# A change to a kernel

A Trainium2 kernel in raw Bass. Each change is traced through the code before it is run; then its result is given, and at the end why.

## The inputs

From the reference program:

~~~python
D_MODEL = 1024
BATCH = 1
SEQ = 256
DEPTH = 2
GRID_W = 64
CTX_LEN = 256
F_GROUPS = 4
F_GROUP_DIM = D_MODEL // 8
F_WIDTH = F_GROUPS * F_GROUP_DIM
HEAD_DIM = 64
N_HEADS = (D_MODEL // 2) // HEAD_DIM
N_KV_HEADS = N_HEADS // 4
GQ = N_HEADS // N_KV_HEADS
Q_WIDTH = N_HEADS * HEAD_DIM
KV_WIDTH = N_KV_HEADS * HEAD_DIM
KV_START = F_WIDTH + Q_WIDTH
MIX_IN = F_WIDTH + Q_WIDTH + 2 * KV_WIDTH
MIX_OUT = F_WIDTH + Q_WIDTH
Q_BLOCK = 128
ROPE_THETA = 10000.0
AXIS_ROT_DIM = HEAD_DIM // 2
ATTN_SCALE = HEAD_DIM ** -0.5
D_INNER = 2 * D_MODEL
SSM_HEAD_DIM = 64
N_SSM_HEADS = D_INNER // SSM_HEAD_DIM
N_GROUPS = 4
HEADS_PER_GROUP = N_SSM_HEADS // N_GROUPS
D_STATE = 128
D_CONV = 5
CONV_PAD = D_CONV // 2
CONV_DIM = D_INNER + 2 * N_GROUPS * D_STATE
SSM_IN = D_INNER + CONV_DIM + 2 * N_SSM_HEADS
CHUNK = 128
DT_MIN = 0.001
DT_MAX = 0.1
A_MIN = 1.0
A_MAX = 16.0
D_FF = 2816
N_EXPERTS = 8
TOP_K = 2
D_FF_EXPERT = 3584
N_EVEN = (DEPTH + 1) // 2
N_ODD = DEPTH // 2
~~~

The reference program's inputs, by name, type and shape:

~~~text
x: float32 [1, 256, 1024]
c: float32 [1, 1024]
ctx: float32 [1, 256, 1024]
c_ctx: float32 [1024]
ada_w: float32 [2, 1024, 6144]
ada_b: float32 [2, 6144]
norm_w: float32 [2, 4, 1024]
mix_in_w: float32 [1, 1024, 1280]
q_norm_w: float32 [1, 64]
k_norm_w: float32 [1, 64]
mix_out_w: float32 [1, 1024, 1024]
ffn_gu_w: float32 [1, 1024, 5632]
ffn_down_w: float32 [1, 2816, 1024]
ssm_in_w: float32 [1, 1024, 5184]
ssm_conv_w: float32 [1, 5, 3072]
ssm_conv_b: float32 [1, 3072]
ssm_dt_bias: float32 [1, 2, 32]
ssm_a_log: float32 [1, 2, 32]
ssm_d: float32 [1, 32]
ssm_norm_w: float32 [1, 2048]
ssm_out_w: float32 [1, 2048, 1024]
router_w: float32 [1, 1024, 8]
moe_gu_w: float32 [1, 8, 1024, 7168]
moe_down_w: float32 [1, 8, 3584, 1024]
~~~

## The kernel

This version passes the check below. Parts that the changes do not touch are left out, as marked.

~~~python
from contextlib import ExitStack
import numpy as np
import concourse.bass as bass
from concourse import mybir
P = 128
D_MODEL = 1024
SEQ = 256
CTX_LEN = 256
GRID_W = 64
F_GROUPS = 4
F_GROUP_DIM = D_MODEL // 8
F_WIDTH = F_GROUPS * F_GROUP_DIM
# ... lines 13 to 18 left out
D_INNER = 2 * D_MODEL
N_SSM_HEADS = 32
N_GROUPS = 4
HPG = 8
D_STATE = 128
D_CONV = 5
CONV_DIM = D_INNER + 2 * N_GROUPS * D_STATE
# ... lines 26 to 30 left out
KC = D_MODEL // P
LAT, CTX = (0, 1), (2, 3)
NBLK = 4
UNIT = 2048
PIECE = 1024
RAW = 6
SPL = 4
UCOL = 256
# ... lines 39 to 42 left out
U_MIXOUT = D_MODEL // UCOL
FFN_STEPS = D_FF // UCOL
FFN_CHUNKS = 2 * FFN_STEPS
# ... lines 46 to 49 left out
MOE_PIECES = 2 * MOE_UNITS
GROUP_UNITS = 5
S_MIXIN = 0
S_MIXOUT = S_MIXIN + U_MIXIN
# ... lines 54 to 60 stand in the diff
N_CONST = 784
V_ADAB, V_CONVB, V_NORM, V_SNORM, V_C, V_CC, V_CONVW = 0, 96, 120, 184, 200, 208, 216
N_COLS = 336
F32 = mybir.dt.float32
# ... lines 65 to 107 left out
def build(nc, A, out):
    es = ExitStack()
    with es:
        def sb(name, shape, dt=F32):
            return es.enter_context(nc.sbuf_tensor(name, shape, dt))
        def sem(name):
            return es.enter_context(nc.semaphore(name))
        bank = [es.enter_context(nc.psum_tensor(f"bank{i}", [P, 512], F32)) for i in range(8)]
        raw = sb("raw", [P, RAW, UNIT])
        hi = sb("hi", [P, SPL, PIECE], F32R)
        lo = sb("lo", [P, SPL, PIECE], F32R)
# ... lines 119 to 129 left out
        ss = sb("ss", [P, 32])
        rms = sb("rms", [P, 32])
        rstd = sb("rstd", [P, 32])
        epsc = sb("epsc", [P, 1])
        AR = 18592
        ar = sb("ar", [P, AR])
        xh = xh_t[:, :].rearrange("p (k n) -> p k n", k=KC)
        xl = xl_t[:, :].rearrange("p (k n) -> p k n", k=KC)
# ... lines 138 to 195 left out
        ptmp = m5.take(D_MODEL)
        pjunk = m5.take(D_MODEL)
# ... lines 198 to 204 left out
        gy = v3(s0.take(16 * SEQ), 16)
# ... lines 206 to 267 left out
        raw_landed = [sem(f"raw_landed{i}") for i in range(RAW)]
        hi_ready, lo_ready, piece_used = sem("hi_ready"), sem("lo_ready"), sem("piece_used")
        m_hi, m_lo, m_used = sem("m_hi"), sem("m_lo"), sem("m_used")
        ada_used, ada_part, ada_col, ada_done = (sem(n) for n in ("ada_used", "ada_part", "ada_col", "ada_done"))
        ld_x, ld_ctx, ld_con, ld_first, ld_vec, ld_qkw, ld_ssm, ld_rw = (
            sem(n) for n in ("ld_x", "ld_ctx", "ld_con", "ld_first", "ld_vec", "ld_qkw", "ld_ssm", "ld_rw"))
        zeroed, vec_t, vec_cols, sc_ready, eps_ready = (
            sem(n) for n in ("zeroed", "vec_t", "vec_cols", "sc_ready", "eps_ready"))
        mod_ready = sem("mod_ready")
        n_ss, n_rms, n_rstd, xn_ready, xt_done, xmod_done, xsplit_hi, xsplit_done = (
            sem(n) for n in ("n_ss", "n_rms", "n_rstd", "xn_ready", "xt_done", "xmod_done", "xsplit_hi", "xsplit_done"))
        lin_evac = sem("lin_evac")
        dft_t1, dft_t1s, dft_out, dft_hi, dft_lo = (sem(n) for n in ("dft_t1", "dft_t1s", "dft_out", "dft_hi", "dft_lo"))
        qk_v, qk_ss, qk_rms, qk_ready, qk_t, qk_tc = (
            sem(n) for n in ("qk_v", "qk_ss", "qk_rms", "qk_ready", "qk_t", "qk_tc"))
        at_s, at_m, at_mx, at_exp, at_r, at_nrm, at_t, at_pt, at_pv, at_oh, at_ol = (
            sem(n) for n in ("at_s", "at_m", "at_mx", "at_exp", "at_r", "at_nrm", "at_t", "at_pt", "at_pv", "at_oh", "at_ol"))
        grow_t, grow_ready = sem("grow_t"), sem("grow_ready")
        po_ss, po_rms, po_rstd, po_t, po_done = (sem(n) for n in ("po_ss", "po_rms", "po_rstd", "po_t", "po_done"))
        sil_done, h_done, ht_t, ht_hi, ht_lo, y_evac = (
            sem(n) for n in ("sil_done", "h_done", "ht_t", "ht_hi", "ht_lo", "y_evac"))
        f_hi, f_lo = sem("f_hi"), sem("f_lo")
        g_hi, first_hi = sem("g_hi"), sem("first_hi")
        dt_rows, dt_cols = sem("dt_rows"), sem("dt_cols")
        dt_v, dt_e, dt_a, dt_t, dt_x = (sem(n) for n in ("dt_v", "dt_e", "dt_a", "dt_t", "dt_x"))
        pr_first = sem("pr_first")
        pr_copy, cv_v, cv_acc, cv_out, tr_t, tr_copy, cb_t, cb_m = (
            sem(n) for n in ("pr_copy", "cv_v", "cv_acc", "cv_out", "tr_t", "tr_copy", "cb_t", "cb_m"))
        zs_done = sem("zs_done")
        xe_ready, st_t, st_v, st_done = (sem(n) for n in ("xe_ready", "st_t", "st_v", "st_done"))
        xdt_ready, bc_t, ce_exp, sg_ready, mt_exp, mt_ready, ce_ready, yy_t = (
            sem(n) for n in ("xdt_ready", "bc_t", "ce_exp", "sg_ready", "mt_exp", "mt_ready", "ce_ready", "yy_t"))
        gy_v, gy_done, gq_done, gn_t, gn_copy, gn_rms, gn_rstd, gf_v, gf_hi, gf_done = (
            sem(n) for n in ("gy_v", "gy_done", "gq_done", "gn_t", "gn_copy", "gn_rms", "gn_rstd", "gf_v", "gf_hi", "gf_done"))
        lg_t, rt_v, rt_e, rt_t, rt_done = (sem(n) for n in ("lg_t", "rt_v", "rt_e", "rt_t", "rt_done"))
        slot_ready, gat_t, gat_mod, gat_hi, gat_lo, gs_ready, gs_t, gT_ready, cmb_t, cmb_add = (
# ... lines 304 to 310 stand in the diff
        vstep, astep = sem("vstep"), sem("astep")
        ssg = [st1, st2, ssg2, sc[:, :, :].rearrange("p k n -> p (k n)")]
        def unit_of_split(s):
# ... lines 314 to 316 left out
        U_MOE = unit_of_split(S_MOE)
        def wcols(w, c0, n):
            return w.rearrange("(t p) n -> p t n", p=P)[:, :, c0:c0 + n]
        def slot(u):
            ffn_u, first_u, end_u = (unit_of_split(s) for s in (S_FFN, S_DT, S_SSMOUT))
            if u < ffn_u:
                return u % RAW
            if u < first_u:
                return (u - ffn_u) % FFN_SLOTS
            return (u - first_u) % (RAW // 2) if u < end_u else (u - end_u) % RAW
# ... lines 327 to 335 left out
        xblk = [xres[:, 0, :], xres[:, 1, :], xctx[:, 0, :], xctx[:, 1, :]]
# ... lines 337 to 342 left out
        POSTS = ([(0, b // 2, b) for b in range(4)] + [(1, b // 2, b) for b in range(4)] +
                 [(2, 0, b) for b in range(2)] + [(3, 0, b) for b in range(2)])
        GROWS = [(0, 0), (0, 1), (1, 0), (1, 1), (2, 0), (3, 0)]
        def grow_tile(r):
            return grow[r] if r < 4 else mgrow[r - 4]
# ... lines 348 to 351 left out
        def grow_of(n):
            return GROWS.index(POSTS[n][:2])
# ... lines 354 to 373 left out
        assert N_PAIRS == N_ADA - ADA_FIRST
# ... lines 375 to 379 left out
        CONV_X, CONV_B, CONV_C = range(4), 4, 5
        def unit_heads(g, q):
            d, hp = divmod(q, 4)
# ... lines 383 to 405 stand in the diff
        RT_N = 1
        def is_pair_unit(s):
            return S_GRP <= s < S_SSMOUT and ssd_order[s - S_GRP][0] == "bc"
# ... lines 409 to 411 left out
        for u in sorted(signals):
            total[slot(u)] += signals[u]
            landed[u] = total[slot(u)]
        PER_SLOT = 16 * (MOE_UNITS // RAW)
        def landed_moe(i, it):
            return total[slot(U_MOE + i)] + 16 * (i // RAW + 1) + it * PER_SLOT
        P_MOE = 2 * S_MOE
        P_GRP, P_SSMOUT = 2 * S_GRP, 2 * S_SSMOUT
        N_GRP = P_SSMOUT - P_GRP
        P_UP, P_DOWN = 2 * S_FFN, 2 * S_FFN + 4 * FFN_STEPS
        J_SLOTS, J_GATHER = 3, 5
        C_MOE, Y_MOE = FFN_CHUNKS, 8
        def wait_from(eng, s, n):
            if not isinstance(n, int) or n > 0:
                eng.wait_ge(s, n)
        def ffn_bank(j, i):
            return bank[4 * (j % 2) + i]
        block = es.enter_context(nc.Block())
        @block.sync
        def _(sp):
            owner = {}
            def free(u):
                if slot(u) in owner:
                    kind, n = owner[slot(u)]
                    if kind == "ada":
                        sp.wait_ge(ada_used, n + 1)
                    else:
                        sp.wait_ge(lo_ready, 2 * (n + 1))
            def load(u, kind, n, dst, src):
                free(u)
                sp.dma_start(dst, src).then_inc(raw_landed[slot(u)], 16)
# ... lines 443 to 450 left out
            def load_cols(s, w, c0, n=UCOL):
                u = unit_of_split(s)
                load(u, "split", s, rawv(u, 8)[:, :, 0:n], wcols(w, c0, n))
# ... lines 454 to 469 left out
            for j in range(FFN_STEPS):
                for i in range(2):
                    load_cols(S_FFN + 2 * j + i, gu, j * UCOL + i * D_FF)
            for i in range(2 * FFN_STEPS):
                s = S_FFN + 2 * FFN_STEPS + i
                u, r = unit_of_split(s), i % FFN_STEPS * UCOL
                load(u, "split", s, rawv(u, 2), dn[r:r + UCOL, :].rearrange("(t p) n -> p t n", p=P))
            w_in = A["ssm_in_w"][0]
# ... lines 478 to 483 stand in the diff
                if kind == "bc":
                    u = unit_of_split(s)
                    load(u, "split", s, rawv(u, 8)[:, :, 0:P], wcols(w_in, b0 + g * P, P))
# ... lines 487 to 493 stand in the diff
                                     (drow, A["ssm_d"][0])):
                        sp.dma_start(dst, src.partition_broadcast(P)).then_inc(ld_ssm, 16)
            for i in range(2 * U_MIXOUT):
                kq, half = SSM_OUT[i]
                if i == RAW // 2:
                    sp.wait_ge(yy_t, N_GROUPS * NQ)
                if i == RAW // 2 + 1:
                    sp.wait_ge(gn_t, N_GROUPS)
                u = unit_of_split(S_SSMOUT + i)
                load(u, "split", S_SSMOUT + i, rawv(u, 4),
# ... lines 504 to 506 left out
            def expert_weights(e, it, first, keep=False):
                gu = A["moe_gu_w"][0][bass.ds(e, 1)].rearrange("o k n -> (o k) n")
                dn = A["moe_down_w"][0][bass.ds(e, 1)].rearrange("o k n -> (o k) n")
                for i, (k, j, h) in enumerate(order_moe):
                    u = U_MOE + i
                    if keep and i == 2 * RAW:
                        sp.wait_ge(y_evac, Y_MOE + 2 * it)
                        sp.dma_start(moe_rows.rearrange("(e p) n -> e p n", p=P)[bass.ds(e - 1, 1)].rearrange("o p n -> (o p) n"),
                                     yexp).then_inc(rows_out, 16)
                    if first and i < RAW:
                        sp.wait_ge(lo_ready, 2 * (S_MOE + i - RAW + 1))
                    else:
                        sp.wait_ge(m_lo, it * MOE_PIECES + 2 * (i - RAW + 1))
                    if k == "d":
                        r = j * MCOL + h * (MCOL // 2)
                        sp.dma_start(rawv(u, 2), dn[r:r + MCOL // 2, :].rearrange("(t p) n -> p t n", p=P)
                                     ).then_inc(raw_landed[slot(u)], 16)
                    else:
                        c = j * MCOL + (D_FF_EXPERT if k == "u" else 0)
                        sp.dma_start(rawv(u, 4), wcols(gu[h * 4 * P:(h + 1) * 4 * P, :], c, MCOL)
                                     ).then_inc(raw_landed[slot(u)], 16)
# ... lines 528 to 542 left out
            for b in range(2):
                sp.wait_ge(po_done, 11 + b)
# ... lines 545 to 547 left out
        def _(pool):
            pool.memset(sc[:, :, :], 0.0).then_inc(zeroed, 1)
            pool.memset(epsc[:, :], EPS).then_inc(eps_ready, 1)
            def hi_grp(r):
                p = P_GRP + r
                u = unit_of_split(p // 2)
                if p % 2 == 0:
                    pool.wait_ge(raw_landed[slot(u)], landed[u])
                pool.wait_ge(piece_used, p - SPL + 1)
                pool.tensor_copy(hi[:, p % SPL, :], raw[:, slot(u), (p % 2) * PIECE:(p % 2 + 1) * PIECE]
                                 ).then_inc(g_hi, 1)
            for p in range(SPL):
                u = unit_of_split(p // 2)
# ... lines 561 to 572 stand in the diff
                    a = d * N_SSM_HEADS + g * HPG
                    pool.tensor_tensor(dst.rearrange("p (h q) -> p h q", h=HPG),
                                       xtok[g % 2][:, blk, :].rearrange("p (h q) -> p h q", h=HPG),
                                       scale[:, blk, a:a + HPG].unsqueeze(2).to_broadcast((P, HPG, 64)),
# ... lines 577 to 588 left out
                def ce_(q):
                    pool.wait_ge(ce_exp, g * NQ + q + 1)
                    pool.tensor_tensor(v3(ce[q % 2], 2), v3(ce[q % 2], 2),
                                       cT[g % 2].unsqueeze(1).to_broadcast((P, 2, 2 * P)), ALU.mult).then_inc(ce_ready, 1)
# ... lines 593 to 600 stand in the diff
                xdt_(0)
                ahead(0)
                xE_(2)
                pool.wait_ge(cv_out, 6 * (g + 1))
# ... lines 605 to 622 left out
            pool.wait_ge(po_done, 10)
# ... lines 624 to 631 left out
        def _(pe):
            mm = pe.matmul
# ... lines 634 to 638 left out
            def wpart(p, t, n, off=0, width=None):
                a = t * n + off
                return hi[:, p % SPL, a:a + (width or n)], lo[:, p % SPL, a:a + (width or n)]
# ... lines 642 to 664 left out
            def norm_t(n):
                pe.wait_ge(xn_ready, n + 1)
                if n >= 2:
                    pe.wait_ge(xmod_done, n - 1)
                for k in range(KC):
                    m = pe.transpose(norm_bank(n, k), xn_of(n)[:, k * P:(k + 1) * P], ident)
                m.then_inc(xt_done, 1)
# ... lines 672 to 821 left out
            def up(j, kind, n0, n1):
                for h in range(2):
                    p = P_UP + 4 * j + 2 * kind + h
                    pe.wait_ge(lo_ready, p + 1)
                    if h == 0 and j >= 2:
                        pe.wait_ge(h_done if kind else sil_done, 2 * j - 2)
                    for c in range(2):
                        o = ffn_bank(j, 2 * kind + c)[:, n0:n1]
                        for t in range(4):
                            k = 4 * h + t
                            w_hi, w_lo = wpart(p, t, UCOL, c * P, P)
# ... lines 833 to 835 left out
                    if n1 == 4 * P:
                        m.then_inc(piece_used, 1)
            def down(q):
                ps, i = divmod(q, FFN_CHUNKS)
                p = P_DOWN + q
                pe.wait_ge(lo_ready, p + 1)
                pe.wait_ge(f_lo, q + 1)
                if i == 0:
                    pe.wait_ge(h_done, FFN_CHUNKS - 2 + 2 * ps)
# ... lines 845 to 849 left out
                m.then_inc(piece_used, 1)
# ... lines 851 to 853 left out
            norm_t(7)
            up(0, 1, 0, 2 * P)
            pe.wait_ge(xsplit_done, 8)
# ... lines 857 to 861 left out
            for q in range(2 * FFN_CHUNKS):
                if q == FFN_CHUNKS + 7:
                    pe.wait_ge(y_evac, 4)
# ... lines 865 to 886 stand in the diff
            m.then_inc(dt_cols, 1)
            def proj(kind, g, i, h):
# ... lines 889 to 899 stand in the diff
                        k = 4 * h + t
                        w_hi, w_lo = wpart(p, t, UCOL, c * P, P)
                        mm(o, w_hi, xh[:, k, 0:w], start=(k == 0), stop=False)
                        mm(o, w_hi, xl[:, k, 0:w], start=False, stop=False)
                        m = mm(o, w_lo, xh[:, k, 0:w], start=False, stop=(k == KC - 1))
                    if c == 0 and h == 1:
                        m.then_inc(pr_first, 1)
                m.then_inc(piece_used, 1)
# ... lines 908 to 986 left out
            def ssm_out(i, h, blocks=LAT):
# ... lines 988 to 990 left out
                pe.wait_ge(lo_ready, p + 1)
                for b in blocks:
                    for t in range(2):
                        k = 4 * kq + 2 * h + t
                        m = tok3(out_bank(b, half)[:, :], xh16[:, k, b * P:(b + 1) * P],
                                 xl16[:, k, b * P:(b + 1) * P], *wpart(p, t, 512),
                                 first=(k == 0), last=(k == 15))
                if blocks[-1] == LAT[-1]:
                    m.then_inc(piece_used, 1)
                elif h == 1:
                    m.then_inc(so_half, 1)
            def project(g, k):
                if g == N_GROUPS:
# ... lines 1004 to 1010 stand in the diff
                if k < 4:
# ... lines 1012 to 1018 stand in the diff
                if k == 9:
                    cb(g)
            def scan(g, k):
# ... lines 1022 to 1024 left out
                elif k < NQ and k >= 2:
# ... lines 1026 to 1033 left out
            def late(g, k):
                if k == 2:
                    pe.wait_ge(gq_done, g + 1)
                    pe.wait_ge(tr_copy, min(5 * (g + 2), 5 * N_GROUPS))
# ... lines 1038 to 1050 left out
            pe.wait_ge(sg_ready, N_GROUPS * NQ)
            for i in range(2, 6):
# ... lines 1053 to 1056 left out
                if i == 4:
                    pe.wait_ge(gy_v, 4 * N_GROUPS)
                    pe.wait_ge(gn_copy, N_GROUPS)
# ... lines 1060 to 1065 left out
            def rows_t(b, half):
                pe.wait_ge(*((po_done, 9 + b) if half else (x_half, b + 1)))
# ... lines 1068 to 1083 left out
            for k in range(KC):
                m = mm(bank[1][:, 0:8], ada[:, 1, 24 + k, 0:1].to_broadcast((P, P)), rw[:, k, :],
                       start=(k == 0), stop=(k == KC - 1))
# ... lines 1087 to 1092 left out
            pe.wait_ge(rt_v, 1)
            mm(bank[1][:, 0:8], strict, mask[:, 0, :], start=True, stop=True)
            mm(bank[1][:, 8:16], strict, mask[:, 1, :], start=True, stop=False)
            mm(bank[1][:, 8:16], ones, mask[:, 0, :], start=False, stop=True).then_inc(rt_t, 1)
            mm(bank[5][:, 0:8], ones, mask[:, 0, :], start=True, stop=False)
            mm(bank[5][:, 0:8], ones, mask[:, 1, :], start=False, stop=True).then_inc(rt_cnt, 1)
            def mpiece(p, a):
                return hi[:, p % SPL, a:a + 512], lo[:, p % SPL, a:a + 512]
            def moe_swiglu(it, at_step):
                ud, cd, td = it * MOE_PIECES, C_MOE + it * MOE_STEPS, it * MOE_STEPS
                for j in range(MOE_STEPS + 2):
                    for kind in ("g", "u") if j < MOE_STEPS else ():
                        o = bank[4 if kind == "g" else 5][:, :]
                        for h in range(2):
                            p = 2 * pos_moe[(kind, j, h)]
# ... lines 1108 to 1111 left out
                            for t in range(4):
                                k = 4 * h + t
                                if t % 2 == 0:
                                    pe.wait_ge(m_lo, ud + p + t // 2 + 1)
# ... lines 1116 to 1127 left out
                    if j >= 2:
                        pe.wait_ge(ht_lo, td + j - 1)
                        if j == 2:
                            pe.wait_ge(y_evac, Y_MOE + 2 * it)
                        for h in range(2):
                            p = 2 * pos_moe[("d", j - 2, h)]
                            for t in range(2):
                                pe.wait_ge(m_lo, ud + p + t + 1)
# ... lines 1136 to 1196 left out
        def _(act):
# ... lines 1198 to 1207 left out
            def hi_piece(p):
                u = unit_of_split(p // 2)
                if p % 2 == 0:
                    act.wait_ge(raw_landed[slot(u)], landed[u])
                if p >= SPL:
                    act.wait_ge(piece_used, p - SPL + 1)
                A_(hi[:, p % SPL, :], raw[:, slot(u), (p % 2) * PIECE:(p % 2 + 1) * PIECE], ACT.Copy
                   ).then_inc(hi_ready, 1)
            def hi_to(n):
                while spl[0] < min(n, P_MOE):
                    if not P_GRP <= spl[0] < P_SSMOUT:
                        hi_piece(spl[0])
                    spl[0] += 1
            def hi_moe(p, it, first=False):
                u = slot(U_MOE + p // 2)
                if p % 2 == 0:
                    act.wait_ge(raw_landed[u], landed_moe(p // 2, it))
                if first and p < SPL:
                    act.wait_ge(piece_used, P_MOE - SPL + p + 1)
                else:
                    act.wait_ge(m_used, it * MOE_PIECES + p - SPL + 1)
                A_(hi[:, p % SPL, :], raw[:, u, (p % 2) * PIECE:(p % 2 + 1) * PIECE], ACT.Copy).then_inc(m_hi, 1)
            steps = [0]
            def own(ins):
                ins.then_inc(astep, 1)
                steps[0] += 1
                act.wait_ge(astep, steps[0])
            act.wait_ge(vec_cols, 3)
            act.wait_ge(zeroed, 1)
            A_(sc[:, :, 0], cols[:, V_C:V_C + KC], ACT.Silu).then_inc(sc_ready, 1)
            A_(sc[:, :, 1], cols[:, V_CC:V_CC + KC], ACT.Silu).then_inc(sc_ready, 1)
            def ada_copy(a):
# ... lines 1240 to 1242 left out
                A_(part, bank[6][:, 0:P], ACT.Copy).then_inc(ada_part, 1)
            def norm_a(n):
                if n < 4:
                    act.wait_ge(*((ld_x, 16) if n < 2 else (ld_ctx, 16)))
                else:
                    act.wait_ge(po_done, n - 3)
# ... lines 1249 to 1252 left out
                A_(xn_of(n), xblk[NORMS[n][2]], ACT.Square, accum_out=ss[:, n:n + 1]).then_inc(n_ss, 1)
                act.wait_ge(n_ss, n + 1)
                A_(rms[:, n:n + 1], ss[:, n:n + 1], ACT.Sqrt, scale=1.0 / D_MODEL, bias=epsc[:, 0:1]).then_inc(n_rms, 1)
            def norm_b(n):
# ... lines 1257 to 1259 left out
                if n >= 2:
                    act.wait_ge(xsplit_done, n - 1)
# ... lines 1262 to 1266 left out
            def post_a(n):
                A_(pjunk if n < 8 else mpjunk, post_src(n), ACT.Square, accum_out=ss[:, 14 + n:15 + n]).then_inc(po_ss, 1)
                act.wait_ge(po_ss, n + 1)
                A_(rms[:, 14 + n:15 + n], ss[:, 14 + n:15 + n], ACT.Sqrt, scale=1.0 / D_MODEL, bias=epsc[:, 0:1]
                   ).then_inc(po_rms, 1)
# ... lines 1272 to 1289 left out
            def stage_1(k, i):
# ... lines 1291 to 1300 left out
                else:
# ... lines 1302 to 1305 left out
                    A_(prob[i % 2][:, 0:nk * P], bank[i % 2][:, 0:nk * P], ACT.Exp, bias=nmx[:, i:i + 1], scale=AT_SCALE,
                       accum_out=rsum[:, i:i + 1]).then_inc(at_exp, 1)
# ... lines 1308 to 1375 left out
            def h_hi(q):
                act.wait_ge(h_done, q % FFN_CHUNKS + 1)
                if q >= 4:
                    act.wait_ge(piece_used, P_DOWN + q - 3)
                n0 = q // FFN_CHUNKS * 2 * P
                A_(fth[:, q % 4, :], hcol(q % FFN_CHUNKS)[:, n0:n0 + 2 * P], ACT.Copy).then_inc(f_hi, 1)
            def y_out(ps):
                act.wait_ge(piece_used, P_DOWN + (ps + 1) * FFN_CHUNKS)
                for half in range(2):
                    A_(y[:, 2 * ps, half * 512:(half + 1) * 512], bank[4 * (1 - ps) + half][:, :], ACT.Copy).then_inc(y_evac, 1)
            norm_b(6)
            norm_b(7)
            for j in range(FFN_STEPS):
# ... lines 1389 to 1391 left out
                act.wait_ge(piece_used, p + 2)
                for c in range(2):
                    if j >= 1:
                        act.wait_ge(h_done, 2 * j - 1 + c)
                    A_(sg[c], ffn_bank(j, c)[:, :], ACT.Silu).then_inc(sil_done, 1)
# ... lines 1397 to 1401 left out
            for q in range(2 * FFN_CHUNKS):
                hi_to(P_DOWN + q + 1 + SPL)
                if q + 4 < 2 * FFN_CHUNKS:
                    h_hi(q + 4)
                n = q - FFN_CHUNKS
                if n == -1:
                    y_out(0)
                if n in (1, 2):
                    act.wait_ge(y_evac, 4)
                    post_a(n + 3)
                if n in (4, 5):
# ... lines 1413 to 1431 stand in the diff
            A_(st2, st2, ACT.Exp, scale=-1.0).then_inc(dt_e, 1)
# ... lines 1433 to 1439 stand in the diff
                    act.wait_ge(zeroed, 3)
                if n >= 2:
                    act.wait_ge(cv_acc, n - 1)
# ... lines 1443 to 1446 left out
                src = bank[i % 2][:, 0:ns * SEQ]
                A_(cacc[n % 2][:, 0:ns * SEQ], src, ACT.Identity, scale=cols[:, a:a + 1],
                   bias=cols[:, V_CONVB + ch:V_CONVB + ch + 1])
                A_(cpad[n % 2][:, 0:ns, 2:2 + SEQ], v3(src, ns), ACT.Copy).then_inc(pr_copy, 1)
            def conv_out(g, i):
# ... lines 1452 to 1455 left out
                src = cacc[n % 2] if i != CONV_C else cacc[n % 2][:, 0:SEQ]
# ... lines 1457 to 1459 left out
                A_(dst, src, ACT.Silu).then_inc(cv_out, 1)
            def tok(g, i):
                act.wait_ge(tr_t, 5 * g + i + 1)
                dst = btok[g % 2][:, :, :] if i == CONV_B else xtok[g % 2][:, :, i * P:(i + 1) * P]
                A_(dst, v3(bank[5 - i % 2][:, :], NBLK), ACT.Copy).then_inc(tr_copy, 1)
            def zs(g, i):
# ... lines 1466 to 1478 stand in the diff
                    act.wait_ge(gn_copy, g + 1)
                    A_(ssg[g], ssg[g], ACT.Sqrt, scale=1.0 / 512, bias=epsc[:, 0:1]).then_inc(gn_rms, 1)
            def norm_hi(g):
                act.wait_ge(gf_v, 4 * (g + 1))
                A_(xh16[:, 4 * g:4 * g + 4, :], gy[:, 4 * g:4 * g + 4, :], ACT.Copy).then_inc(gf_hi, 1)
            def project(g, k):
                hi_to(used_by(g - 1, k) + SPL)
                if g == N_GROUPS:
# ... lines 1487 to 1490 left out
                    if k == 4:
                        act.wait_ge(piece_used, 2 * S_SSMOUT)
# ... lines 1493 to 1497 left out
                    return
                for i in {1: (0, 1), 3: (2, 3), 5: (4, 5), 8: (6, 7)}.get(k, ()):
                    if i >= 2:
# ... lines 1501 to 1507 stand in the diff
            def ce_(g, q):
                n = g * NQ + q
                act.wait_ge(bc_t, n + 1)
                if n >= 2:
                    act.wait_ge(yy_t, n - 1)
                A_(ce[q % 2], bank[2 + q % 2][:, :], ACT.Exp, scale=-1.0).then_inc(ce_exp, 1)
# ... lines 1514 to 1521 left out
            def state_out(g, d):
# ... lines 1523 to 1525 left out
                A_(hst[d][0], bank[4][:, :], ACT.Copy).then_inc(st_done, 1)
# ... lines 1527 to 1538 left out
            def late(g, k):
                x = xs[:, g % 2, :, :]
                if k == 1:
                    act.wait_ge(gy_done, g + 1)
                    A_(x, gy[:, 4 * g:4 * g + 4, :], ACT.Square).then_inc(gq_done, 1)
                if k == 3:
                    act.wait_ge(gn_t, g + 1)
                    A_(ssg[g], bank[5][:, 0:SEQ], ACT.Copy).then_inc(gn_copy, 1)
# ... lines 1547 to 1569 left out
            def out_square(b, half):
# ... lines 1571 to 1575 left out
                A_((mpjunk, yexp)[b][:, half * 512:(half + 1) * 512], out_bank(b, half)[:, :], ACT.Square,
                   accum_out=ss[:, c:c + 1]).then_inc(o_sq, 1)
# ... lines 1578 to 1656 left out
            def end_square(i, count):
                b, half = divmod(i, 2)
                act.wait_ge(cmb_add, count)
                A_((mt32, mt32b)[b][:, half * 512:(half + 1) * 512], yout[:, b, half * 512:(half + 1) * 512], ACT.Square,
                   accum_out=ss[:, 26 + i:27 + i]).then_inc(e_sq, 1)
            def end_rms(n):
                act.wait_ge(po_ss, n + 1)
                A_(rms[:, 14 + n:15 + n], ss[:, 14 + n:15 + n], ACT.Sqrt, scale=1.0 / D_MODEL, bias=epsc[:, 0:1]
                   ).then_inc(po_rms, 1)
# ... lines 1666 to 1690 left out
        def _(dve):
            TT, TS, STT = dve.tensor_tensor, dve.tensor_scalar, dve.scalar_tensor_tensor
            spl = [0]
            def lo_sub(p, u, h, done):
                TT(lo[:, p % SPL, :], raw[:, u, h * PIECE:(h + 1) * PIECE], hi[:, p % SPL, :].bitcast(F32), ALU.subtract
                   ).then_inc(done, 1)
            def lo_to(n):
                while spl[0] < min(n, P_MOE):
                    p = spl[0]
                    if P_GRP <= p < P_SSMOUT:
                        dve.wait_ge(g_hi, p - P_GRP + 1)
                    else:
                        dve.wait_ge(*((first_hi, p + 1) if p < SPL else
                                      (hi_ready, p + 1 - SPL - (N_GRP if p >= P_SSMOUT else 0))))
                    lo_sub(p, slot(unit_of_split(p // 2)), p % 2, lo_ready)
                    spl[0] += 1
            def lo_moe(p, it):
                dve.wait_ge(m_hi, it * MOE_PIECES + p + 1)
                lo_sub(p, slot(U_MOE + p // 2), p % 2, m_lo)
            steps = [0]
            def own(ins):
                ins.then_inc(vstep, 1)
                steps[0] += 1
                dve.wait_ge(vstep, steps[0])
            for i, (n, c) in enumerate(((96, V_NORM), (120, V_ADAB), (120, V_CONVW))):
                dve.wait_ge(vec_t, i + 1)
                dve.tensor_copy(cols[:, c:c + n], bank[5 + i][:, 0:n]).then_inc(vec_cols, 1)
            def ada_take(a):
                l, c = divmod(a, N_ADA // 2)
                dve.wait_ge(ada_col, a + 1)
                TT(ada[:, l, 4 * c:4 * c + 4, :], v3(bank[7][:, 0:8], 4),
                   cols[:, V_ADAB + l * 48 + 4 * c:V_ADAB + l * 48 + 4 * c + 4].unsqueeze(2).to_broadcast((P, 4, 2)),
                   ALU.add).then_inc(ada_done, 1)
# ... lines 1724 to 1726 left out
            def scale_cols(m):
                l, w = divmod(m, 2)
                STT(moda[:, m, :, :], ada[:, l, 24 * w + KC:24 * w + 2 * KC, :], 1.0, norm_w(l, 2 * w),
                    ALU.add, ALU.mult).then_inc(mod_ready, 1)
# ... lines 1731 to 1734 left out
            def norm_a(n):
                dve.wait_ge(n_rms, n + 1)
                dve.reciprocal(rstd[:, n:n + 1], rms[:, n:n + 1]).then_inc(n_rstd, 1)
                dve.wait_ge(n_rstd, n + 1)
                TS(xn_of(n), xblk[NORMS[n][2]], rstd[:, n:n + 1], None, ALU.mult).then_inc(xn_ready, 1)
            def norm_b(n):
                b = NORMS[n][2]
                dve.wait_ge(xmod_done, n + 1)
                dve.tensor_copy(xh[:, :, b * P:(b + 1) * P], v3(t32_of(n), KC)).then_inc(xsplit_hi, 1)
                dve.wait_ge(xsplit_hi, n + 1)
                TT(xl[:, :, b * P:(b + 1) * P], v3(t32_of(n), KC), xh[:, :, b * P:(b + 1) * P].bitcast(F32), ALU.subtract
                   ).then_inc(xsplit_done, 1)
            def post(n):
                m, s, b = POSTS[n]
                t = ptmp if n < 8 else mptmp
                dve.wait_ge(po_rms, n + 1)
                dve.reciprocal(rstd[:, 14 + n:15 + n], rms[:, 14 + n:15 + n]).then_inc(po_rstd, 1)
                dve.wait_ge(po_rstd, n + 1)
                dve.wait_ge(grow_ready, grow_of(n) + 1)
                STT(t, post_src(n), rstd[:, 14 + n:15 + n], grow_tile(grow_of(n)), ALU.mult, ALU.mult
                    ).then_inc(po_t, 1)
                dve.wait_ge(po_t, n + 1 if n < 8 else n - 1)
                TT(xblk[b], xblk[b], t, ALU.add).then_inc(po_done, 1)
# ... lines 1758 to 1890 left out
            def y_out(ps):
                dve.wait_ge(piece_used, P_DOWN + (ps + 1) * FFN_CHUNKS)
                for half in range(2):
                    dve.tensor_copy(y[:, 2 * ps + 1, half * 512:(half + 1) * 512], bank[4 * (1 - ps) + 2 + half][:, :]
                                    ).then_inc(y_evac, 1)
            norm_b(6)
            norm_b(7)
            for j in range(FFN_STEPS):
                p = P_UP + 4 * j
                for i in range(3):
                    lo_to(p + i + 1 + SPL)
                dve.wait_ge(piece_used, p + 4)
                for c in range(2):
                    dve.wait_ge(sil_done, 2 * j + c + 1)
                    TT(hcol(2 * j + c), sg[c], ffn_bank(j, 2 + c)[:, :], ALU.mult).then_inc(h_done, 1)
                lo_to(p + 4 + SPL)
                if j == FFN_STEPS - 3:
# ... lines 1908 to 1914 stand in the diff
                if n == -1:
                    y_out(0)
                if n in (2, 3):
                    post(n + 2)
                if n in (5, 6):
# ... lines 1920 to 1934 stand in the diff
               ).then_inc(dt_v, 1)
            dve.wait_ge(dt_v, 1)
            STT(st2, st1, -1.0, st1, ALU.mult, ALU.max).then_inc(dt_v, 1)
# ... lines 1938 to 1941 left out
            own(TS(st3, st2, 2.0, None, ALU.add))
            own(dve.reciprocal(st3, st3))
# ... lines 1944 to 1947 left out
            for k in range(7, 0, -1):
                own(STT(p_, p_, 1.0 / (2 * k + 1), st3, ALU.add, ALU.mult))
            own(STT(p_, p_, 1.0, st2, ALU.add, ALU.mult))
            own(TS(st1, st1, 0.0, None, ALU.max))
            d_ = dt_[:, :, :].rearrange("p b n -> p (b n)")
            own(STT(d_, p_, 2.0, st1, ALU.mult, ALU.add))
            STT(dta[:, :, :], dt_[:, :, :], 1.0, arow.unsqueeze(1).to_broadcast((P, NBLK, 64)), ALU.mult, ALU.mult
                ).then_inc(dt_a, 1)
            TT(selr, ident[:, 0:64], ident[:, 64:128], ALU.add).then_inc(dt_x, 1)
            def conv(g, i):
# ... lines 1958 to 1964 stand in the diff
                    return cpad[n % 2][:, 0:ns, t:t + SEQ], cols[:, a:a + 1]
                side = [t for t in range(D_CONV) if t != D_CONV // 2]
                for j, t in enumerate(side):
# ... lines 1968 to 1970 left out
                    STT(o, x, w, o, ALU.mult, ALU.add).then_inc(cv_v if t < D_CONV - 1 else cv_acc, 1)
            def norm_ab(g):
                dve.wait_ge(gn_rms, g + 1)
                dve.reciprocal(ssg[g], ssg[g]).then_inc(gn_rstd, 1)
# ... lines 1975 to 2131 left out
            def add(it, b):
# ... lines 2133 to 2254 left out
~~~

## The check

Each version is built for the chip and then run in the instruction-level simulator with its race detector on. The run must end, and the outputs must be finite and agree with the reference within bounds. A version can fail by a data race, a semaphore race, a deadlock, NaN or inf, wrong values, a read of memory that it has not written, or a refusal by the build. The simulator fills memory that was never written with NaN and refuses most reads of bytes that still belong to an earlier tile.

## Change 1, to the kernel above

~~~diff
--- before.py
+++ after.py
@@ -54,7 +54,7 @@
 S_FFN = S_MIXOUT + 2 * U_MIXOUT
 S_DT = S_FFN + 4 * FFN_STEPS
 S_GRP = S_DT + 1
-S_SSMOUT = S_GRP + N_GROUPS * GROUP_UNITS
+S_SSMOUT = S_GRP + N_GROUPS * GROUP_UNITS + 1
 S_MOE = S_SSMOUT + 2 * U_MIXOUT
 CAP = 128
 C_ID, C_ONE, C_TF, C_TB, C_ST, C_IO, C_I8, C_SEL = 0, 128, 256, 384, 512, 640, 768, 776
@@ -304,7 +304,7 @@
             sem(n) for n in ("slot_ready", "gat_t", "gat_mod", "gat_hi", "gat_lo", "gs_ready", "gs_t", "gT_ready", "cmb_t", "cmb_add"))
         rw_scaled, lg_const, rt_cnt = (sem(n) for n in ("rw_scaled", "lg_const", "rt_cnt"))
         so_half, o_sq, o_ev, ph_t, x_half = (sem(n) for n in ("so_half", "o_sq", "o_ev", "ph_t", "x_half"))
-        e_sq = sem("e_sq")
+        e_sq, y_sq = sem("e_sq"), sem("y_sq")
         rx_t, rx_act, rx_dve = (sem(n) for n in ("rx_t", "rx_act", "rx_dve"))
         stored = sem("stored")
         rows_out, row_ready, rows_in = sem("rows_out"), sem("row_ready"), sem("rows_in")
@@ -383,23 +383,28 @@
             return d, hp, d * N_SSM_HEADS + g * HPG + 2 * hp
         def state_of(d, b):
             return hst[d][b if d == 0 else 1 - b]
-        ssd_order = []
+        ssd_order = [("z", 0, 0), ("z", 0, 1), ("dt", 0, 0)]
+        U_DTC, PRE = 2, 6
         for g in range(N_GROUPS + 1):
             if g < N_GROUPS:
                 ssd_order += [("x", g, 0), ("x", g, 1), ("bc", g, 0)]
-            if g >= 1:
+            if g >= 2:
                 ssd_order += [("z", g - 1, 0), ("z", g - 1, 1)]
         ssd_at = {key: n for n, key in enumerate(ssd_order)}
-        assert len(ssd_order) == N_GROUPS * GROUP_UNITS
+        assert S_GRP + len(ssd_order) == S_SSMOUT
+        N_PROJ = len(ssd_order) - 1
+        def proj_no(u):
+            return u if u < U_DTC else u - 1
         def conv_unit(g, i):
             return ssd_at[("x", g, i // 2) if i < 4 else ("bc", g, 0)]
         SLOTS = 10
         def used_by(g, k):
-            if g < 0:
-                return 2 * S_GRP + min(k, 6)
+            base = 2 * S_GRP + PRE
+            if g < 1:
+                return base + 6 * (g + 1) + min(k, 6)
             if g < N_GROUPS - 1:
-                return 2 * S_GRP + 6 + 10 * g + k
-            return 2 * S_GRP + 6 + 10 * g + min(k, 4) + max(0, k - 6)
+                return base + 12 + 10 * (g - 1) + k
+            return base + 12 + 10 * (g - 1) + min(k, 4) + max(0, k - 6)
         LIN_MIXOUT = U_MIXIN * NBLK
         LIN_SSMOUT = LIN_MIXOUT + 2 * NBLK
         P_MIXOUT, N_MIXOUT = 2 * S_MIXOUT, 4 * U_MIXOUT
@@ -478,6 +483,9 @@
             x0, b0, c0 = D_INNER, 2 * D_INNER, 2 * D_INNER + N_GROUPS * D_STATE
             load_cols(S_DT, w_in, D_INNER + CONV_DIM, 2 * N_SSM_HEADS)
             for n, (kind, g, i) in enumerate(ssd_order):
+                if n == U_DTC:
+                    load_cols(S_GRP + n, w_in, D_INNER + CONV_DIM, 2 * N_SSM_HEADS)
+                    continue
                 s = S_GRP + n
                 if n == 1:
                     sp.wait_ge(f_lo, FFN_CHUNKS + 4)
@@ -487,7 +495,7 @@
                     sp.dma_start(rawv(u, 8)[:, :, P:2 * P], wcols(w_in, c0 + g * P, P)).then_inc(raw_landed[slot(u)], 16)
                 else:
                     load_cols(s, w_in, (x0 if kind == "x" else 0) + g * 512 + i * UCOL)
-                if n == 2:
+                if n == 4:
                     sp.wait_ge(xsplit_done, N_SSM + 4)
                     for dst, src in ((dbias, A["ssm_dt_bias"].rearrange("l d h -> (l d h)")),
                                      (arow, A["ssm_a_log"].rearrange("l d h -> (l d h)")),
@@ -561,12 +569,12 @@
                 if p % 2 == 0:
                     pool.wait_ge(raw_landed[slot(u)], landed[u])
                 pool.tensor_copy(hi[:, p, :], raw[:, slot(u), (p % 2) * PIECE:(p % 2 + 1) * PIECE]).then_inc(first_hi, 1)
-            for r in range(SPL - 2):
+            for r in range(PRE + 2):
                 hi_grp(r)
             pool.wait_ge(xsplit_done, N_SSM + 4)
             for t in cpad:
                 pool.memset(t, 0.0).then_inc(zeroed, 1)
-            for r in range(SPL - 2, 6 + SPL):
+            for r in range(PRE + 2, PRE + 6 + SPL):
                 hi_grp(r)
             for g in range(N_GROUPS):
                 def scaled_x(dst, blk, scale, d, done):
@@ -593,8 +601,8 @@
                 pool.wait_ge(dt_x, 3)
                 pool.wait_ge(tr_copy, 5 * g + 4)
                 def ahead(k):
-                    r = 6 + SPL + 10 * g + k
-                    if r < N_GRP:
+                    r = PRE + 6 + SPL + (k if g == 0 else 6 + 10 * (g - 1) + k)
+                    if r < N_GRP and (g > 0 or k < 6):
                         hi_grp(r)
                 xE_(0)
                 xE_(1)
@@ -865,22 +873,40 @@
                 if q in (FFN_CHUNKS + 7, FFN_CHUNKS + 8):
                     norm_t(q - FFN_CHUNKS + 1)
                 down(q)
-            pe.wait_ge(y_evac, 8)
-            for blocks, n in ((LAT, 10), (CTX, 12)):
-                if blocks is CTX:
-                    norm_t(10)
-                    norm_t(11)
-                pe.wait_ge(xsplit_done, n)
+            def dt_in(blocks, unit):
+                a = blocks[0] * P
                 for h in range(2):
-                    p = 2 * S_DT + h
+                    p = 2 * unit + h
                     pe.wait_ge(lo_ready, p + 1)
-                    a = blocks[0] * P
                     for t in range(4):
                         k = 4 * h + t
                         m = tok3(bank[4 + blocks[0] // 2][0:64, 0:2 * P], *wpart(p, t, UCOL, 0, 64),
                                  xh[:, k, a:a + 2 * P], xl[:, k, a:a + 2 * P], first=(k == 0), last=(k == KC - 1))
-                    if blocks is CTX:
-                        m.then_inc(piece_used, 1)
+                    m.then_inc(piece_used, 1)
+            def z_first(i, h):
+                p = 2 * (S_GRP + i) + h
+                pe.wait_ge(lo_ready, p + 1)
+                for c in range(2):
+                    o = bank[6 + i][:, c * SEQ:(c + 1) * SEQ]
+                    for t in range(4):
+                        k = 4 * h + t
+                        w_hi, w_lo = wpart(p, t, UCOL, c * P, P)
+                        mm(o, w_hi, xh[:, k, 0:SEQ], start=(k == 0 and c == 0), stop=False, skip_group_check=True)
+                        mm(o, w_hi, xl[:, k, 0:SEQ], start=False, stop=False, skip_group_check=True)
+                        m = mm(o, w_lo, xh[:, k, 0:SEQ], start=False, stop=(k == KC - 1 and c == 1), skip_group_check=True)
+                    if c == 0 and h == 1:
+                        m.then_inc(pr_first, 1)
+                m.then_inc(piece_used, 1)
+            pe.wait_ge(xsplit_done, 10)
+            dt_in(LAT, S_DT)
+            z_first(0, 0)
+            z_first(0, 1)
+            norm_t(10)
+            norm_t(11)
+            z_first(1, 0)
+            z_first(1, 1)
+            pe.wait_ge(xsplit_done, 12)
+            dt_in(CTX, S_GRP + U_DTC)
             pe.wait_ge(dt_rows, 2)
             for b in range(NBLK):
                 m = pe.transpose(bank[6][:, 64 * b:64 * b + 64], dtr[:, b * P:(b + 1) * P], ident[0:64, 0:64])
@@ -889,11 +915,11 @@
                 n = ssd_at[(kind, g, i)]
                 p = 2 * (S_GRP + n) + h
                 pe.wait_ge(lo_ready, p + 1)
-                if h == 0 and n == 0:
+                if h == 0 and n == U_DTC + 1:
                     pe.wait_ge(xmod_done, 12)
                 for c in range(2):
-                    if h == 0 and n > 0:
-                        pe.wait_ge(pr_copy, 2 * n - 1 + c)
+                    if h == 0 and n > U_DTC + 1:
+                        pe.wait_ge(pr_copy, 2 * proj_no(n) - 1 + c)
                     w = 512 if kind == "x" or (kind == "bc" and c == 0) else SEQ
                     o = bank[c][:, 0:w]
                     for t in range(4):
@@ -1004,7 +1030,7 @@
                     if k < 4:
                         proj("z", g - 1, k // 2, k % 2)
                     if k == 6:
-                        pe.wait_ge(pr_copy, 2 * N_GROUPS * GROUP_UNITS)
+                        pe.wait_ge(pr_copy, 2 * N_PROJ)
                     if k >= 6:
                         ssm_out((k - 6) // 2, (k - 6) % 2)
                     return
@@ -1012,7 +1038,7 @@
                     proj("x", g, k // 2, k % 2)
                 elif k < 6:
                     proj("bc", g, 0, k - 4)
-                elif g > 0:
+                elif g > 1:
                     proj("z", g - 1, (k - 6) // 2, k % 2)
                 if k >= 5:
                     to_tok(g, k - 5)
@@ -1413,19 +1439,31 @@
                     norm_a(n + 4)
                 if n in (9, 10):
                     norm_b(n - 1)
-            y_out(1)
-            act.wait_ge(y_evac, 8)
-            post_a(6)
-            post_a(7)
+            act.wait_ge(piece_used, P_DOWN + 2 * FFN_CHUNKS)
+            for n in (6, 7):
+                for half in range(2):
+                    c = 26 + 2 * (n - 6) + half
+                    A_(pjunk[:, half * 512:(half + 1) * 512], bank[2 * (n - 6) + half][:, :], ACT.Square,
+                       accum_out=ss[:, c:c + 1]).then_inc(y_sq, 1)
+                if n == 6:
+                    act.wait_ge(y_sq, 2)
+            for n in (6, 7):
+                act.wait_ge(po_ss, n + 1)
+                A_(rms[:, 14 + n:15 + n], ss[:, 14 + n:15 + n], ACT.Sqrt, scale=1.0 / D_MODEL, bias=epsc[:, 0:1]
+                   ).then_inc(po_rms, 1)
             norm_a(10)
             norm_a(11)
             norm_b(10)
             norm_b(11)
-            act.wait_ge(piece_used, 2 * S_DT + 2)
+            for i in range(2):
+                for c in range(2):
+                    act.wait_ge(piece_used, 2 * (S_GRP + i) + 2)
+                    A_(gy[:, 2 * i + c, :], bank[6 + i][:, c * SEQ:(c + 1) * SEQ], ACT.Copy).then_inc(pr_copy, 1)
+            act.wait_ge(pr_copy, 4)
+            A_(gy[:, 0:4, :], gy[:, 0:4, :], ACT.Silu).then_inc(zs_done, 1)
+            act.wait_ge(piece_used, 2 * (S_GRP + U_DTC) + 2)
             for i in range(2):
                 A_(dtr[:, i * 2 * P:(i + 1) * 2 * P], bank[4 + i][0:64, 0:2 * P], ACT.Copy).then_inc(dt_rows, 1)
-            for h in range(2):
-                hi_to(2 * S_DT + h + 1 + SPL)
             act.wait_ge(ld_ssm, 48)
             A_(arow, arow, ACT.Exp).then_inc(dt_e, 1)
             act.wait_ge(dt_v, 2)
@@ -1433,7 +1471,7 @@
             def conv_in(g, i):
                 n, u = 6 * g + i, conv_unit(g, i)
                 if i % 2 == 0:
-                    act.wait_ge(pr_first, u + 1)
+                    act.wait_ge(pr_first, proj_no(u) + 1)
                 else:
                     act.wait_ge(piece_used, 2 * (S_GRP + u) + 2)
                 if n == 0:
@@ -1466,13 +1504,13 @@
                 u = ssd_at[("z", g, i)]
                 for c in range(2):
                     if c == 0:
-                        act.wait_ge(pr_first, u + 1)
+                        act.wait_ge(pr_first, proj_no(u) + 1)
                     else:
                         act.wait_ge(piece_used, 2 * (S_GRP + u) + 2)
                     A_(gy[:, 4 * g + 2 * i + c, :], bank[c][:, 0:SEQ], ACT.Copy).then_inc(pr_copy, 1)
                 if i == 1:
                     z = gy[:, 4 * g:4 * g + 4, :]
-                    act.wait_ge(pr_copy, 2 * u + 2)
+                    act.wait_ge(pr_copy, 2 * proj_no(u) + 2)
                     A_(z, z, ACT.Silu).then_inc(zs_done, 1)
             def norm_rms(g0, g1):
                 for g in range(g0, g1):
@@ -1501,7 +1539,7 @@
                         conv_out(g, i - 2)
                     if i < 6:
                         conv_in(g, i)
-                if k in (7, 9) and g > 0:
+                if k in (7, 9) and g > 1:
                     zs(g - 1, (k - 7) // 2)
                 if k >= 5:
                     tok(g, k - 5)
@@ -1908,7 +1946,7 @@
                     for q in range(4):
                         h_lo(q)
             for q in range(2 * FFN_CHUNKS):
-                lo_to(P_DOWN + q + 1 + SPL)
+                lo_to(min(P_DOWN + q + 1 + SPL, 2 * S_GRP + 1))
                 if q + 4 < 2 * FFN_CHUNKS:
                     h_lo(q + 4)
                 n = q - FFN_CHUNKS
@@ -1920,15 +1958,33 @@
                     norm_a(n + 3)
                 if n in (10, 11):
                     norm_b(n - 2)
-            y_out(1)
-            post(6)
-            post(7)
+            def post_psum(n):
+                m, s, b = POSTS[n]
+                dve.wait_ge(po_rms, n + 1)
+                dve.reciprocal(rstd[:, 14 + n:15 + n], rms[:, 14 + n:15 + n]).then_inc(po_rstd, 1)
+                dve.wait_ge(po_rstd, n + 1)
+                for half in range(2):
+                    o = slice(half * 512, (half + 1) * 512)
+                    i = STT(ptmp[:, o], bank[2 * (n - 6) + half][:, :], rstd[:, 14 + n:15 + n], grow_tile(grow_of(n))[:, o],
+                            ALU.mult, ALU.mult)
+                i.then_inc(po_t, 1)
+                dve.wait_ge(po_t, n + 1)
+                TT(xblk[b], xblk[b], ptmp, ALU.add).then_inc(po_done, 1)
+            for n in (6, 7):
+                c = 26 + 2 * (n - 6)
+                dve.wait_ge(y_sq, 2 * (n - 6) + 2)
+                TT(ss[:, 14 + n:15 + n], ss[:, c:c + 1], ss[:, c + 1:c + 2], ALU.add).then_inc(po_ss, 1)
+                if n == 6:
+                    lo_to(2 * S_GRP + 2)
+            post_psum(6)
+            post_psum(7)
             norm_a(10)
             norm_a(11)
+            lo_to(2 * S_GRP + 4)
             norm_b(10)
             norm_b(11)
-            for h in range(2):
-                lo_to(2 * S_DT + h + 1 + SPL)
+            lo_to(2 * S_GRP + PRE)
+            lo_to(2 * S_GRP + PRE + 2)
             dve.wait_ge(ld_ssm, 48)
             dve.wait_ge(dt_cols, 1)
             TT(v3(st1, NBLK), v3(bank[6][:, 0:256], NBLK), dbias.unsqueeze(1).to_broadcast((P, NBLK, 64)), ALU.add
@@ -1958,7 +2014,7 @@
                 n = 6 * g + i
                 ch = (4 * g, 4 * g + 1, 4 * g + 2, 4 * g + 3, 16 + g, 20 + g)[i]
                 ns = 1 if i == CONV_C else 2
-                dve.wait_ge(pr_copy, 2 * conv_unit(g, i) + i % 2 + 1)
+                dve.wait_ge(pr_copy, 2 * proj_no(conv_unit(g, i)) + i % 2 + 1)
                 o = v3(cacc[n % 2][:, 0:ns * SEQ], ns)
                 def tap(t):
                     a = V_CONVW + t * 24 + ch
~~~

### Trace

1. Hunks in order.
- `S_SSMOUT` grows by one unit.
- New semaphore `y_sq`.
- `ssd_order` puts z(0,0), z(0,1) and a second "dt" unit first; adds `proj_no`, `PRE = 6`, and a new `used_by`.
- SP loads the dt unit at n == 2, and moves the `ld_ssm` loads to n == 4.
- Pool `hi_grp` ranges and `ahead` are re-indexed.
- PE drops `pe.wait_ge(y_evac, 8)`; adds `dt_in` (banks 4, 5) and `z_first` (banks 6, 7).
- `proj` waits are re-indexed and z for g = 1 is removed from `project`; the final `pr_copy` wait becomes 2 * `N_PROJ`.
- ACT drops `y_out(1)`, squares banks 0 to 3 straight into `pjunk` and `ss[26..29]`, copies banks 6 and 7 into `gy`, and re-indexes `conv_in` and `zs`.
- DVE caps `lo_to`, drops `y_out(1)`, adds `post_psum` and the `ss` sums, and re-indexes `conv`.

2. Unit order. n = 0, 1 are z0; 2 is dt; 3, 4, 5 are x0, x0, bc0; 6 to 8 are group 1; 9 to 13 are group 2 with z1; 14 to 18 are group 3 with z2; 19, 20 are z3. That is 21 units, matching 4 * 5 + 1, so the assertion holds. `used_by(-1,k)` ends at 2*S_GRP+12, `used_by(0,k)` at +18, `used_by(1,k)` runs from +18 to +27, `used_by(2,k)` from +28 to +37, and `used_by(3,k)` reaches +42 = 2*S_SSMOUT.

3. Pool pieces. r = 0..7, then 8..15. `ahead` gives 16..21 for g = 0 (k < 6), 22..31 for g = 1, 32..41 for g = 2, and 42 or more (cut off by `N_GRP`) for g = 3. Every piece is converted once, in order. r = 7 waits for `piece_used` P_GRP+4, which both `z_first` units supply without needing Pool's later `memset`. r = 8 waits for P_GRP+5, supplied by the first half of `dt_in(CTX, ...)`.

4. Raw slots. S_DT, z0, z1 and dt take slots 0, 1, 2, 0, then the cycle continues modulo 3; the last unit, number 21 from S_DT, is in slot 0. The first output unit also takes slot 0, and `free` waits on that owner's `lo_ready`. The n == 1 wait still guards slot 2. The n == 4 wait on `xsplit_done` 12 needs no unit beyond z1, so SP does not block its own producer.

5. Does the new DVE order stall? With FFN_CHUNKS = 22, P_DOWN+44 = 2*S_DT. The capped `lo_to` reaches piece 2*S_GRP at q = 42, where Pool needs `piece_used` P_DOWN+43, that is `down(42)`; its `f_lo` 43 came at q = 38. Piece 2*S_GRP+1 needs `down(43)`, already fed. `lo_to(2*S_GRP+4)` needs the S_DT pieces used, and `dt_in(LAT, S_DT)` waits for `xsplit_done` 10 and for `lo_ready` of its own two pieces, which the capped `lo_to` has already split. Pieces +4 and +5 need `z_first(0)`; +6 and +7 need `z_first(1)`, issued after `norm_t(11)`, whose `xn_ready` 12 came from `norm_a(11)`. No cycle arises here.

6. Direct PSUM post. The second FFN pass left block 2 in banks 0, 1 and block 3 in banks 2, 3, by the removed copies `bank[4 * (1 - ps) + half]` and `+ 2 + half`. `bank[2 * (n - 6) + half]` picks the same ones. DVE awaits `y_sq` 4 before `post_psum`, so ACT's squares have finished with all four banks. `pjunk` is rewritten only after `act.wait_ge(y_sq, 2)`. Each STT has one PSUM tensor input, which is legal. `po_ss` now gets 7 and 8 from DVE, after ACT's six, and ACT waits for 8 before any later increment.

7. Can PE overwrite banks 0 to 3 early, now that its wait is gone? Its next writes are to banks 4 and 6. `norm_t(10)` waits for `xn_ready` 11, which DVE gives after both `post_psum` calls. `norm_bank` is left out. The old order held dt in bank 4 across `norm_t(10)` and `norm_t(11)`, so bank 4 is excluded, but whether bank 6 is free there is not visible.

8. `z_first` groups. Only c == 0, k == 0 starts, clearing the bank's bits; c == 1 then overwrites its clear columns. This follows the one-start idiom the Trainium skill's PSUM page gives for two groups in one bank. ACT reads banks 6 and 7 after `piece_used`, and `dt_rows` 2 follows those copies in ACT's order before PE transposes into bank 6.

9. `pr_first` counts z_first as 1 and 2, and x(0,0) has `proj_no` 2, so it waits for 3. `pr_copy` is 4 after z; conv 0 waits for 5; unit n = 4 waits for 5 and 6. The total is 2 * 20 = 40 = 2 * `N_PROJ`.

10. Which waits belonged to the removed blocks? `y_out(ps)` gives two `y_evac` increments on ACT and two on DVE. `y_out(0)` makes 4, matching the kept `act.wait_ge(y_evac, 4)`. `y_out(1)` made 8, matching the removed waits for 8. Both calls are deleted, and the replacements increment `y_sq`, `po_ss` and `po_t`. So `y_evac` stays at 4 after the FFN.

11. Who still counts on 8? `C_MOE, Y_MOE = FFN_CHUNKS, 8` is not in the diff. `moe_swiglu` has, at j == 2, `pe.wait_ge(y_evac, Y_MOE + 2 * it)` ahead of the first down matmuls. At it = 0 that asks for 8. The formula adds 2 per pass, so each expert's evacuation gives two increments, after the down products that this wait precedes. In the passing code the base 8 is exactly the FFN's 4 + 4, leaving no room for other increments in between. The base is now 4, so the value is short by 4.

12. Following it on: PE stops at it = 0, j == 2. The down pieces are never consumed, so `m_used` stalls; ACT's `hi_moe`, DVE's `lo_moe` and SP's expert loads then stop too. SP's `y_evac` wait for the kept rows has the same stale base. No printed line supplies the missing four increments. The MoE evacuation lines are left out, but they read banks that PE has not yet written.

13. Weighing. The unit, piece and projection counts agree. An overlap of `gy` or bank 6 with the norm buffers is possible but rests on unseen lines. The lost four `y_evac` increments against the unchanged `Y_MOE = 8` stop PE on every schedule. The forecast is a deadlock in the first expert pass.

Verdict before the run: it deadlocks (chance of passing: 4 in 100).

### Result

The version failed with a data race.

~~~text
RaceCondition: Single-core race (core 0)
WRITE(hi) without proper synchronization with prior op READ(hi) which is PE instruction #5234, but this WRITE is only synchronized with PE instructions through #5225.
Prior Instruction I-7554 :  PE Matmult out=[dt.float32@bank3_set:[[512, 128], [1, 512]]] in=[dt.float32r@hi_set:[[4096, 128], [1, 512]], dt.float32r@xl_t_set+3200:[[4096, 128], [1, 128]]] start_tensor_calc=False stop_tensor_calc=False tile_size=(128, 128) tile_position=(0, 0) 
Current Instruction I-12536 : ACT Activation wait:S[piece_used]>=171 out=[dt.float32r@hi_set:[[4096, 128], [1, 1024]]] in=[dt.float32@raw_set+4096:[[12288, 128], [1, 1024]], 0, 1, 0] func=ActivationFunctionType.Copy  update:S[m_hi]++1
~~~

## Trying a fix

The message names ACT's first expert copy: it writes slot 0 of `hi` after `piece_used` >= 171, while PE #5234 still reads slot 0 for bank 3; that wait covers PE only through #5225. The inputs give `S_MOE` = 87 and `P_MOE` = 174. `hi_moe` with p = 0 asks for 174 - 4 + 0 + 1 = 171, which is right only when `P_MOE` is a multiple of `SPL`. It was 172; the extra unit in `S_SSMOUT` made it 174. Slot 0 now belongs to piece 172 and slot 1 to piece 173, which need 173 and 174; slots 2 and 3 need 171 and 172. The repair can wait by slot; PE's expert indexing can then stay. `Y_MOE` needs mending too: steps 10 to 12 show `y_evac` stopping at 4, against a base of 8.

~~~diff
--- before.py
+++ after.py
@@ -426,5 +426,5 @@
         P_UP, P_DOWN = 2 * S_FFN, 2 * S_FFN + 4 * FFN_STEPS
         J_SLOTS, J_GATHER = 3, 5
-        C_MOE, Y_MOE = FFN_CHUNKS, 8
+        C_MOE, Y_MOE = FFN_CHUNKS, 4
         def wait_from(eng, s, n):
             if not isinstance(n, int) or n > 0:
@@ -1250,5 +1250,5 @@
                     act.wait_ge(raw_landed[u], landed_moe(p // 2, it))
                 if first and p < SPL:
-                    act.wait_ge(piece_used, P_MOE - SPL + p + 1)
+                    act.wait_ge(piece_used, P_MOE - SPL + (p - P_MOE) % SPL + 1)
                 else:
                     act.wait_ge(m_used, it * MOE_PIECES + p - SPL + 1)
~~~

The four waits become 173, 174, 171 and 172, each covering the last reader of its slot. `lo_moe` follows through `m_hi`. ACT now waits for the last output pieces two copies earlier; this could stall only if PE still needed ACT work placed after those copies, which is unlikely since the last four pieces are already split. With base 4, the expert waits match the increments that remain. A left-out literal tied to 8, or another fault past this point, is the main risk. Chance of passing: 82 in 100.

The patched version passed the check.

The run confirms that the two edits together clear the race and let the kernel end with agreeing values; neither was tested alone, and the patched version was not run on a chip. The patch cures the fault. It keeps the order of the slots, so p = 0 waits for 173, although slot 2 is free at 171. That the last four pieces are already split was likely but rests on left-out lines. The printed code shows no other place to mend.

## Why change 1 failed

The rule comes from the code's ring arithmetic: a slot may be rewritten only after the piece that last occupied it, so a ring that restarts its index at 0 must also restart on a multiple of its size, or wait in each slot at least for the piece that was there. In the passing kernel the base was such a multiple, and that alone made slot and wait name the same piece.

The second fault has a counting rule: a wait may ask only for increments that still exist, so removing four lowers every later base by four. A chip is exposed to the first fault too: nothing orders ACT after those reads, so weights can be replaced before PE uses them (not run).

The trace in hindsight. No step compared the slots of the MoE ring with its first waits; step 12 names `hi_moe` only for the stall it forecasts. Step 1 noted that "`S_SSMOUT` grows by one unit", and steps 2 and 3 followed the pieces only inside the group range. That the base could shift by 2 modulo 4 without harm was never tested. The printed lines `P_MOE = 2 * S_MOE`, `act.wait_ge(piece_used, P_MOE - SPL + p + 1)` and `hi[:, p % SPL, :]` would have shown it.

Steps 10 to 12 name a second fault, `Y_MOE` = 8 against four remaining increments. The patched version sets it to 4 and passes, which agrees with the finding; the resulting deadlock was not run by itself. Step 13 ranked it first, although the race comes with the first expert piece, before PE reaches j == 2.

To carry over. When a change inserts units into a stream that feeds a small ring, recompute every later base modulo the ring size, and check that any phase that restarts its slot index at 0 still waits for the piece that occupies that slot.
